# A change to a kernel

A Trainium2 kernel in Tile for eight cores. Each change is traced through the code before it is run; then its result is given, and at the end why.

## The inputs

From the reference program:

~~~python
D_MODEL = 1024
BATCH = 1
SEQ = 512
DEPTH = 2
N_HEADS_A = 4
HEAD_DIM_A = 128
WIDTH_A = N_HEADS_A * HEAD_DIM_A
CONV_A = 4
CHUNK = 64
SSM_WIDTH = 512
SSM_GROUP = 16
N_GROUPS = SSM_WIDTH // SSM_GROUP
SSM_STATE = 64
D_IN_AB = 4 * WIDTH_A + 2 * N_HEADS_A + SSM_WIDTH
D_MIX_AB = WIDTH_A + SSM_WIDTH
POOL_WINDOWS = (2, 4, 8, 16)
POOL_GROUP = D_MODEL // len(POOL_WINDOWS)
MEM_LEN = 256
N_HEADS_X = 4
HEAD_DIM_X = D_MODEL // N_HEADS_X
D_FF = 2816
CONV_FFN = 3
RMS_EPS = 1e-6
N_EVEN = (DEPTH + 1) // 2
N_ODD = DEPTH // 2
kernel_name = "hybrid_deltanet_s5_pool_decoder"
~~~

The reference program's inputs, by name, type and shape, before any split over the cores:

~~~text
x: bfloat16 [1, 512, 1024]
mem: bfloat16 [1, 256, 1024]
norm_mix_g: bfloat16 [2, 1024]
norm_xa_g: bfloat16 [2, 1024]
norm_ffn_g: bfloat16 [2, 1024]
norm_mem_g: bfloat16 [1024]
norm_final_g: bfloat16 [1024]
w_in_ab: bfloat16 [1, 1024, 2568]
conv_qkv_a: bfloat16 [1, 4, 1536]
a_log_a: bfloat16 [1, 4]
dt_bias_a: bfloat16 [1, 4]
onorm_g_a: bfloat16 [1, 128]
ssm_lambda_re: bfloat16 [1, 32, 64]
ssm_lambda_im: bfloat16 [1, 32, 64]
ssm_b_re: bfloat16 [1, 32, 64, 16]
ssm_b_im: bfloat16 [1, 32, 64, 16]
ssm_c_re: bfloat16 [1, 32, 16, 64]
ssm_c_im: bfloat16 [1, 32, 16, 64]
ssm_d: bfloat16 [1, 32, 16]
ssm_log_dt: bfloat16 [1, 32]
w_glu_b: bfloat16 [1, 512, 512]
b_glu_b: bfloat16 [1, 512]
w_out_ab: bfloat16 [1, 1024, 1024]
pool_w: bfloat16 [1, 4, 256, 256]
pool_scale: bfloat16 [1, 1024]
xa_wq: bfloat16 [2, 1024, 1024]
xa_wkv: bfloat16 [2, 1024, 2048]
xa_wo: bfloat16 [2, 1024, 1024]
ffn_w_up: bfloat16 [2, 1024, 5632]
ffn_conv: bfloat16 [2, 3, 5632]
ffn_w_down: bfloat16 [2, 2816, 1024]
~~~

## The kernel

This version passes the check below. Parts that the changes do not touch are left out, as marked.

~~~python
# ... lines 1 to 3 stand in the diff
import ml_dtypes
BF = mybir.dt.bfloat16
F32 = mybir.dt.float32
FR = mybir.dt.float32r
I32 = mybir.dt.int32
AF = mybir.ActivationFunctionType
ALU = mybir.AluOpType
AX = mybir.AxisListType
NPBF = ml_dtypes.bfloat16
NT = 80
HALO = 16
EPS = 1e-6
RG = [list(range(8))]
WINS = (2, 4, 8, 16)
FW = 352
DBG = {}
def input_shard_spec():
    ax = ("core_a", "core_b", "hbm")
    return {
        "ssm_lambda_re": (None, ax, None),
        "ssm_lambda_im": (None, ax, None),
        "ssm_b_re": (None, ax, None, None),
        "ssm_b_im": (None, ax, None, None),
        "ssm_c_re": (None, ax, None, None),
        "ssm_c_im": (None, ax, None, None),
        "ssm_d": (None, ax, None),
        "ssm_log_dt": (None, ax),
        "ffn_w_down": (None, ax, None),
    }
def _consts():
    p = np.arange(128)
    j, i = p[:, None], p[None, :]
    ident = np.eye(128, dtype=np.float32)
    triu = (j <= i).astype(np.float32)
    negm16 = -((j < i) & (j // 8 == i // 8)).astype(np.float32)
    f32pack = np.concatenate([ident, negm16], axis=1).astype(np.float32)
    maskinc = np.where(j <= i, 0.0, -1e30).astype(np.float32)
    mm = []
    for l in (8, 16, 32, 64):
        mm.append(((j // (2 * l) == i // (2 * l)) & (j // l < i // l)).astype(np.float32))
    sgn = np.where(p < 64, 1.0, -1.0).astype(np.float32)[:, None]
    b1 = np.concatenate([ident, np.ones((128, 128), np.float32) / 1024.0, np.ones((128, 128), np.float32), triu], axis=1)
# ... lines 46 to 49 left out
    for r in range(8):
        tok = 64 * r - HALO + np.arange(NT)
        row[r, :NT] = np.where(tok < 0, 1e18, 0.0)
        t2 = 64 * r + np.arange(64)
        for gi, w in enumerate(WINS):
            row[r, NT + gi * 64:NT + (gi + 1) * 64] = 1.0 / np.clip(t2 + 1, 1, w)
    return f32pack, b1.astype(NPBF), b2.astype(NPBF), row
def kernel(tc, ins, outs):
    nc = tc.nc
    out = outs[0]
    V, S, P, T = nc.vector, nc.scalar, nc.gpsimd, nc.tensor
    def dbg(name, ap):
        if name in DBG:
            nc.sync.dma_start(out=DBG[name], in_=ap)
    pid = nc.sync.partition_id()
    head = pid // 2
    other = head * 2 + (pid + 1) % 2
    half = pid % 2
    f32c, b1c, b2c, rowc = _consts()
    cf = nc.inline_tensor(f32c, name="cf32")
    cb1 = nc.inline_tensor(b1c, name="cb1")
    cb2 = nc.inline_tensor(b2c, name="cb2")
    crow = nc.inline_tensor(rowc, name="crow")
    with tc.sbuf_pool(name="sb", bufs=1) as sb, \
            tc.psum_pool(name="ps", bufs=8) as psp:
        def bank(shape, dt=F32):
            return psp.tile(shape, dt, tag="b", name="b", bufs=6)
        def bank2(shape, dt=F32):
            return psp.tile(shape, dt, tag="s", name="s", bufs=2)
        def act_set(after, nxt_name="natural_log_exp_and_others"):
# ... lines 80 to 100 left out
        SD = nc.sync.dma_start
# ... lines 102 to 106 left out
        SD(out=k1[:], in_=cb1[:])
        ident, ones_ms, ones, triub = (k1[:, 128 * n:128 * n + 128] for n in range(4))
# ... lines 109 to 112 left out
        SD(out=gall[0:16, :], in_=ins["norm_mix_g"].rearrange("l (k p) -> (l k) p", p=128))
# ... lines 114 to 121 left out
        SD(out=cvr[0:4, :], in_=cv[:, bass.ds(head * 128 + 512, 128)])
        SD(out=ldt[:], in_=ins["ssm_log_dt"][0:1, :].to_broadcast([128, 4]))
        for hh in range(2):
            q = slice(hh * 64, hh * 64 + 64)
# ... lines 126 to 129 left out
        SD(out=kf[:], in_=cf[:])
# ... lines 131 to 133 left out
        SD(out=ab[:, 0:1], in_=ins["a_log_a"][0:1, bass.ds(head, 1)].to_broadcast([128, 1]), allow_slow_non_contiguous=True)
        SD(out=ab[:, 1:2], in_=ins["dt_bias_a"][0:1, bass.ds(head, 1)].to_broadcast([128, 1]), allow_slow_non_contiguous=True)
        wcol(0, 128, head * 128)
        SD(out=cvr[4:8, :], in_=cv[:, bass.ds(head * 128, 128)])
        SD(out=cvr[8:12, 0:64], in_=cv[:, bass.ds(pid * 64 + 1024, 64)])
        SD(out=cvr[8:12, 64:128], in_=cv[:, bass.ds(other * 64 + 1024, 64)])
        wcol(384, 64, pid * 64 + 2056)
        wcol(448, 64, pid * 64 + 1536)
        wcol(256, 64, pid * 64 + 1024)
        wcol(320, 64, other * 64 + 1024)
        k2 = pl1.tile([128, 128 + 4 * 128], BF, name="k2")
        SD(out=k2[:], in_=cb2[:])
# ... lines 146 to 149 left out
        for hh in range(2):
            q = slice(hh * 64, hh * 64 + 64)
# ... lines 152 to 154 left out
        SD(out=c3[:, 0:64], in_=ins["ssm_c_re"][0].rearrange("g h p -> (g h) p"))
        SD(out=c3[:, 64:128], in_=ins["ssm_c_im"][0].rearrange("g h p -> (g h) p"))
        SD(out=c3[:, 128:192], in_=ins["ssm_c_re"][0].rearrange("g h p -> (g h) p"))
        dcol = plS.tile([16, 4], BF, name="dcol")
        SD(out=dcol[:], in_=ins["ssm_d"][0].rearrange("g h -> h g"), allow_slow_non_contiguous=True)
# ... lines 160 to 164 left out
        def mem_loads():
            for i in range(2):
                SD(out=mt[i][:], in_=ins["mem"][0][i * 128:(i + 1) * 128, :])
            for l in range(2):
                for kv in range(2):
                    SD(out=wkv[l, kv][:], in_=ins["xa_wkv"][l][:, bass.ds(pid * 128 + kv * 1024, 128)].rearrange("(k p) n -> p k n", p=128))
# ... lines 171 to 173 left out
        SD(out=gall[48:56, :], in_=ins["norm_mem_g"].rearrange("(k p) -> k p", p=128))
        onhb = pl1.tile([128, 1], BF, name="onhb")
        SD(out=onhb[64:128, :], in_=ins["onorm_g_a"][0:1, bass.ds(half * 64, 64)].rearrange("o c -> c o"), allow_slow_non_contiguous=True)
# ... lines 177 to 181 left out
        def late_loads():
            SD(out=xw[HALO:NT, :], in_=ins["x"][0][bass.ds(pid * 64, 64), :])
            hp = ((pid + 7) % 8) * 64 + 64 - HALO
            SD(out=xw[0:HALO, :], in_=ins["x"][0][bass.ds(hp, HALO), :])
            for l in range(2):
                for gv in range(2):
                    SD(out=cwr[l][3 * gv:3 * gv + 3, :], in_=ins["ffn_conv"][l][:, bass.ds(pid * FW + gv * 2816, FW)])
            SD(out=mrow[:], in_=crow[bass.ds(pid, 1), 0:NT])
            SD(out=rcf[:].rearrange("p g t -> p (g t)"), in_=crow[bass.ds(pid, 1), NT:NT + 256].to_broadcast([128, 256]))
            SD(out=gfin[:], in_=ins["norm_final_g"].rearrange("(k p) -> k p", p=128))
        def rstd(dst, src, scale, eps, tmp):
            a = S.activation(tmp, src, AF.Ln, scale=scale, bias=eps)
            b = S.activation(dst, tmp, AF.Exp, scale=-0.5)
# ... lines 195 to 198 left out
        ET = mybir.EngineType
        ms = tc.manual_schedule(engines={ET.PE, ET.Activation, ET.DVE, ET.Pool})
        ms.__enter__()
        s4 = lambda n, dt=F32: plS.tile([128, 4], dt, name=n)
        b1_ = lambda ap, n: ap.unsqueeze(2).to_broadcast([128, 4, n])
# ... lines 204 to 240 left out
        def reduce2pi(dst, src, ni, nf_):
            V.tensor_scalar(ni, src, float(1.0 / (2 * np.pi)), None, op0=ALU.mult)
            V.tensor_copy(nf_, ni)
            V.scalar_tensor_tensor(dst, nf_, -C1, src, op0=ALU.mult, op1=ALU.add)
            V.scalar_tensor_tensor(dst, nf_, -C2, dst, op0=ALU.mult, op1=ALU.add)
# ... lines 246 to 251 left out
        def fold(col, n, engs, bufs=1):
            w = plA.tile([128, 8, n], FR, tag=f"wr{n}", name="wr", bufs=bufs)
            st = 8 // len(engs)
            for j, eng in enumerate(engs):
                q = slice(j * st, j * st + st)
                eng.tensor_tensor(w[:, q, :], wz[:, q, col:col + n], gc0[:, q].unsqueeze(2).to_broadcast([128, st, n]), op=ALU.mult)
            return w
        xps = []
        for i in range(4):
            pt = bank([128, 8, 128], BF)
            for k in range(8):
                T.transpose(pt[:, k, :], xt[i][:, k * 128:(k + 1) * 128], ident)
            xps.append(pt)
        pg = bank2([128, 16], BF)
        T.transpose(pg[:], gall[0:16, :], ident[0:16, 0:16])
        def warm(n):
            pw_ = bank2([128, 512])
            for i_ in range(n):
                T.matmul(pw_[:], lhsT=ident, rhs=k1[:], start=True, stop=True)
        warm(3)
        pcv = bank2([128, 4], BF)
        T.transpose(pcv[:], cvr[0:4, :], ident[0:4, 0:4])
# ... lines 274 to 276 left out
        def evx(i, h, eng):
            dst, src_ = xnT[:, 4 * h:4 * h + 4, i * 128:(i + 1) * 128], xps[i][:, 4 * h:4 * h + 4]
            if eng is V:
                V.tensor_copy(dst, src_)
            else:
                S.activation(dst, src_, AF.Copy)
        V.tensor_copy(kr[:, 0:128], ident)
# ... lines 284 to 301 left out
        def mkdiag(n, eng):
            eng.tensor_tensor(diag[:, 4 * n:4 * n + 4, :], ident.unsqueeze(1).to_broadcast([128, 4, 128]),
                              cvc[:, 4 * n:4 * n + 4].unsqueeze(2).to_broadcast([128, 4, 128]), op=ALU.mult)
# ... lines 305 to 310 left out
        P.tensor_tensor(mk[:], b1_(tre[:], 17), kk[:, 64:81].unsqueeze(1).to_broadcast([128, 4, 17]), op=ALU.mult)
        S.activation(mk[:], mk[:], AF.Exp)
        def proj(w):
            p = bank([128, 512])
# ... lines 315 to 325 left out
        def conv(n0, hpd):
            pc = bank([128, 512])
            for t in range(4):
                T.matmul(pc[:], lhsT=diag[:, n0 * 4 + t, :], rhs=hpd[:, t:t + 512], start=(t == 0), stop=(t == 3))
            return pc
        def thalf(src):
            th = pl1.tile([128, 512], F32, tag="th", name="th", bufs=2)
            S.activation(th[:], src[:], AF.Tanh, scale=0.5)
            return th
        def silu2(nm, pc, th):
            s2 = pl1.tile([128, 512], FR, tag="s2_" + nm, name="s2_" + nm)
            V.scalar_tensor_tensor(s2[:], th[:], 1.0, pc[:], op0=ALU.add, op1=ALU.mult)
            return s2
        def tr4(src):
            pt = bank([128, 4, 128])
# ... lines 341 to 343 left out
        def newton(eng, x, scale, eps, nm, n=4, hook=None):
            vv, hv_, aa, yy = (pl1.tile([128, n], F32, name=nm + s_) for s_ in ("v", "h", "a", "y"))
            yi = pl1.tile([128, n], I32, name=nm + "i")
            eng.tensor_scalar(vv[:], x, scale, eps, op0=ALU.mult, op1=ALU.add)
            eng.tensor_scalar(yi[:], vv[:].bitcast(I32), -0.5, 1597463007.0, op0=ALU.mult, op1=ALU.add)
# ... lines 349 to 536 left out
        def outer(dst, pa, xa, pb2, xb, op, eng):
# ... lines 538 to 542 left out
            eng.tensor_tensor(m1[:], pa.unsqueeze(3).to_broadcast(sh4), xa[:].unsqueeze(2).to_broadcast(sh4), op=ALU.mult)
            eng.tensor_tensor(m2[:], pb2.unsqueeze(3).to_broadcast(sh4), xb[:].unsqueeze(2).to_broadcast(sh4), op=ALU.mult)
# ... lines 545 to 553 left out
        for n in range(2):
            T.transpose(pC[:, n, :], c3[:, 64 * n:64 * n + 128], ident[0:64, 0:64])
# ... lines 556 to 566 left out
        def f_gq():
            S.activation(gt[:], pu_[:], AF.Copy)
            st_["thq"] = thalf(pcq)
        def f_s2q():
            st_["q2T"] = silu2("q", pcq, st_["thq"])
        def f_qe():
            V.tensor_tensor(fl(qe), st_["q2T"][:], fl(qe), op=ALU.mult)
        st_ = {}
# ... lines 575 to 579 left out
        def fill(n=1):
            for _ in range(n):
# ... lines 582 to 591 left out
        def f_pv(h):
            if h == 0:
                st_["pvp"] = bank([128, 512])
            for k in range(4 * h, 4 * h + 4):
                T.matmul(st_["pvp"][:], lhsT=wv_[:, k, :], rhs=xnT[:, k, :], start=(k == 0), stop=(k == 7))
        def f_hv():
            st_["hv"] = hpad("v", st_["pvp"])
        def f_cv():
            st_["pcv"] = conv(2, st_["hv"])
            st_["thv"] = thalf(st_["pcv"])
        U8 = pl1.tile([128, 4, 64], FR, name="U8")
        def f_silu_v():
            st_["v2T"] = silu2("v", st_["pcv"], st_["thv"])
            f_close()
        def f_vb():
            pvt = tr4(st_["v2T"])
            V.tensor_tensor(vb[:], pvt[:], bc4(hbeta[:]), op=ALU.mult)
        def f_kbg():
            for c in range(4):
                S.activation(kbg[:, c, :], kb[:, c, :], AF.Copy, scale=egc[:, 0, c:c + 1])
        def f_kd(cs_=range(4)):
            for c in cs_:
                S.activation(kd[:, c, :], khat[:, c, :], AF.Copy, scale=kdc[:, c:c + 1])
        def f_qk():
            pKQ = bank([128, 4, 128])
            for c in range(4):
                T.matmul(pKQ[:, c, :], lhsT=khT[:, c, :], rhs=st_["q2T"][:, c * 128:(c + 1) * 128], start=True, stop=True)
            V.tensor_tensor(QKT[:], pKQ[:], EQ[:], op=ALU.mult)
        def f_sqq():
            st_["sqq"] = pl1.tile([128, 512], BF, tag="sq", name="sq", bufs=2)
            S.activation(st_["sqq"][:], st_["q2T"][:], AF.Square)
        rqs = pl1.tile([128, 4], F32, name="rqs")
        rq2 = pl1.tile([128, 4], F32, name="rq2")
        def f_pqq():
            pqq = bank2([128, 4])
            for c in range(4):
                T.matmul(pqq[:, c:c + 1], lhsT=st_["sqq"][:, c * 128:(c + 1) * 128], rhs=ones[:, 0:1], start=True, stop=True)
            sqs = pl1.tile([128, 4], F32, name="sqs")
            V.tensor_copy(sqs[:], pqq[:])
            st_["sqs"] = sqs
        def f_nq():
            sqs = st_["sqs"]
# ... lines 634 to 640 left out
        def f_gate1():
            thg = pl1.tile([128, 512], F32, tag="th", name="thg", bufs=2)
            S.activation(thg[64:128, :], gt[64:128, :], AF.Tanh, scale=0.5)
            aset(NLE)
            P.tensor_tensor(thg[64:128, :], thg[64:128, :], gt[64:128, :], op=ALU.mult)
            P.tensor_tensor(gs[64:128, :], gs[64:128, :], thg[64:128, :], op=ALU.add)
# ... lines 647 to 663 left out
        def f_gc():
            pg2 = bank2([128, 56], BF)
            T.transpose(pg2[:], gall[:], ident[0:56, 0:56])
# ... lines 667 to 674 left out
        def f_m2():
            rsm = mw["rsm"]
            prm = bank2([128, 2, 128])
            for i in range(2):
                T.matmul(prm[:, i, :], lhsT=rsm[:, i:i + 1].to_broadcast([128, 128]), rhs=identf, start=True, stop=True)
            S.activation(rmb[:], prm[:].rearrange("p a b -> p (a b)"), AF.Copy)
        def f_m3(i, h):
            pt = bank2([128, 4, 128], BF)
            for k in range(4):
                T.transpose(pt[:, k, :], mt[i][:, (4 * h + k) * 128:(4 * h + k + 1) * 128], ident)
            S.activation(mw["memT"][:, 4 * h:4 * h + 4, i * 128:(i + 1) * 128], pt[:], AF.Copy)
        wkrs = {}
        def f_close():
            cmA.__exit__(None, None, None)
# ... lines 689 to 694 left out
        def f_wkr(l, kv, eng):
            dst = mw["k", l][:] if kv == 0 else mw["v"][:, :, l, :]
            eng.tensor_tensor(dst, wkv[l, kv][:], gc[:, 6, :].unsqueeze(2).to_broadcast([128, 8, 128]), op=ALU.mult)
        def f_k(l, h):
            if h == 0:
                st_["pk"] = bank2([128, 256])
            for k in range(2 * h, 2 * h + 2):
                T.matmul(st_["pk"][:], lhsT=mw["k", l][:, k, :], rhs=mw["memT"][:, k, :], start=(k == 0), stop=(k == 7))
            if h == 3:
                V.tensor_tensor(ksh[:, l, :], st_["pk"][:], rmb[:], op=ALU.mult)
        def f_v(m, h):
            if h == 0:
                st_["pv"] = bank2([128, 2, 128])
            p_ = st_["pv"]
            for k in range(4 * h, 4 * h + 4):
                T.matmul(p_[:], lhsT=mw["memT"][:, k, m * 128:(m + 1) * 128], rhs=mw["v"][:, k], start=(k == 0), stop=(k == 7))
            if h:
                S.activation(vsh[:, :, m * 128:(m + 1) * 128], p_[:], AF.Copy, scale=mw["rsm"][:, m:m + 1])
        dgs = []
        gf = sb.tile([128, 8], F32, name="gf")
        x0 = sb.tile([128, 8, NT], BF, name="x0")
        FT = [(0, 128), (128, 128), (256, 96)]
        def f_misc():
            for l in range(2):
                pw_ = bank2([128, 3, 6], BF)
                for j, (o_, w_) in enumerate(FT):
                    T.transpose(pw_[0:w_, j, :], cwr[l][:, o_:o_ + w_], ident[0:6, 0:6])
                cc_ = sb.tile([128, 3, 6], F32, name=f"cc{l}")
                V.tensor_copy(cc_[:, 0:2], pw_[:, 0:2])
                V.tensor_copy(cc_[0:96, 2], pw_[0:96, 2])
                dgs.append(cc_)
            pgf = bank2([128, 8], BF)
            T.transpose(pgf[:], gfin[:], ident[0:8, 0:8])
            V.tensor_copy(gf[:], pgf[:])
            px = bank2([128, 8, NT], BF)
            for k in range(8):
                T.transpose(px[:, k, :], xw[:, k * 128:(k + 1) * 128], ident[0:NT, 0:NT])
            gate[0] = S.activation(x0[:], px[:], AF.Copy)
# ... lines 733 to 736 left out
        yT = pl1.tile([64, 8, 64], FR, name="yT")
# ... lines 738 to 740 left out
        def o_O0():
            outer(O0[:].rearrange("p g (t h) -> p g t h", t=9), pr[:, :, 0:9], CX, pi[:, :, 0:9], CS, ALU.add, P)
        def o_W(n, eng):
            if n == 0:
                outer(W[:, 0], pr[:, :, 9:17], BX, pi[:, :, 9:17], BS, ALU.add, eng)
# ... lines 746 to 751 left out
        def angW():
# ... lines 753 to 756 left out
            bp = lambda a_: a_.unsqueeze(3).to_broadcast(sh4)
            bx = lambda a_: a_[:].unsqueeze(2).to_broadcast(sh4)
            V.tensor_scalar(h8[:], hr[:], 8.0, None, op0=ALU.mult)
            reduce2pi(h8[:], h8[:], ni_[:], nf[:])
            V.tensor_tensor(a64, b1_(h8[:], 64), kk[:, 0:64].unsqueeze(1).to_broadcast([128, 4, 64]), op=ALU.mult)
# ... lines 762 to 765 left out
            V.scalar_tensor_tensor(a64, nfa, -C1, a64, op0=ALU.mult, op1=ALU.add)
            V.scalar_tensor_tensor(a64, nfa, -C2, a64, op0=ALU.mult, op1=ALU.add)
            V.tensor_tensor(W[:, 0], m1[:], m2[:], op=ALU.add)
        def f_sin():
            S.activation(sT, a64, AF.Sin)
            S.activation(a64, a64, AF.Abs)
            S.activation(cT, a64, AF.Sin, scale=-1.0, bias=halfpi[:])
        dI = plS.tile([16, 4, 16], F32, name="dI")
        P.tensor_tensor(dI[:], ident[0:16, 0:16].unsqueeze(1).to_broadcast([16, 4, 16]), dcol[:].unsqueeze(2).to_broadcast([16, 4, 16]), op=ALU.mult)
        def f_kp():
# ... lines 776 to 778 left out
            S.activation(Kp[:, :, 128:256], pK[:], AF.Copy)
            P.tensor_tensor(Kp[:, :, 128:144], Kp[:, :, 128:144], dI[:], op=ALU.add)
            for t in range(8):
                SD(out=Tm[16 * t:16 * t + 16].bitcast(F32), in_=Kp[:, :, 128 - 16 * t:256 - 16 * t].bitcast(F32))
        def f_wt(n):
# ... lines 784 to 786 left out
            S.activation(WT[:, n], pWt[:], AF.Copy)
# ... lines 788 to 793 left out
        def f_scan():
            V.tensor_tensor(za[:], za[:], zb[:], op=ALU.add)
            V.tensor_tensor_scan(f2(zz), f2(RH), f2(za), 0.0, ALU.mult, ALU.add)
            zc = st_["zc"] = pl1.tile([128, 2, 4, 64], FR, name="zc")
# ... lines 798 to 800 left out
        def f_py(g2):
            zc = st_["zc"]
            if g2 == 0:
                st_["pY"] = bank2([128, 4, 64])
            pY = st_["pY"]
# ... lines 806 to 809 left out
            if g2 == 3:
                ysq = st_["ysq"] = pl1.tile([128, 4, 64], F32, tag="za", name="ysq")
                yy_ = st_["ysb"] = pl1.tile([128, 4, 64], F32, name="ysb")
                S.activation(ysq[:], pY[:], AF.Square)
                S.activation(yy_[:], pY[:], AF.Copy)
        GS = float(-2 * np.sqrt(2 / np.pi))
        def g1a():
            ysq = st_["ysq"]
            V.tensor_scalar(ysq[:], ysq[:], 0.044715, 1.0, op0=ALU.mult, op1=ALU.add)
            V.tensor_tensor(ysq[:], ysq[:], st_["ysb"][:], op=ALU.mult)
            V.tensor_scalar(ysq[:], ysq[:], -27.0, None, op0=ALU.max)
        def g1b(n):
            if n == 0:
                st_["yth"] = pl1.tile([128, 4, 64], F32, tag="zb", name="yth")
                S.activation(st_["yth"][:], st_["ysq"][:], AF.Exp, scale=GS)
            elif n == 1:
                S.activation(st_["yth"][:], st_["yth"][:], AF.Ln, bias=1.0)
            else:
                S.activation(st_["yth"][:], st_["yth"][:], AF.Exp, scale=-1.0)
                V.scalar_tensor_tensor(y2[:], st_["yth"][:], 2.0, st_["ysb"][:], op0=ALU.mult, op1=ALU.mult)
                ydr = drp.tile([8, 16, 4, 64], F32, name="ydr")
                SD(out=ydr[:].rearrange("t h g c -> (t h) g c"), in_=y2[:].bitcast(F32))
                for g in range(4):
                    SD(out=yT[16 * g:16 * g + 16].bitcast(F32), in_=ydr[:][:, :, g, :].rearrange("t h c -> h t c"))
        def f_yt():
            yv = yT[:].rearrange("p t (s c) -> p s c t", c=8)
            dv = lambda a_, d0, d1, s0: send[0:64, s0:8, a_, d0:d1].rearrange("p s (c t) -> p s c t", t=8)
            yh = yv[:, 0:7, 6:8, :]
            S.activation(dv(0, 0, 16, 1), yh, AF.Copy)
            V.tensor_copy(dv(0, 16, 80, 0), yv)
            P.tensor_tensor(dv(1, 0, 16, 1), yh, dv(0, 0, 16, 1), op=ALU.subtract)
            V.tensor_tensor(dv(1, 16, 80, 0), yv, dv(0, 16, 80, 0), op=ALU.subtract)
        def wins(rows, slots, eng):
            for s_ in slots:
                w_ = yfull[rows, 64 * s_:64 * s_ + NT]
                eng.tensor_copy(send[rows, s_, 0, :], w_)
                eng.tensor_tensor(send[rows, s_, 1, :], w_, send[rows, s_, 0, :], op=ALU.subtract)
# ... lines 847 to 860 left out
        def mkmt(l):
            Mts[l] = mw["plC"].tile([128, 4, 128], FR, tag="Mt", name=f"Mt{l}", bufs=4)
            P.tensor_tensor(Mts[l][:], B[:], mmask[l].unsqueeze(1).to_broadcast([128, 4, 128]), op=ALU.mult)
        o_O0()
        o_W(1, P)
        for c in C4:
            pp = bank([128, 2, 128])
            T.matmul(pp[:, 0, :], lhsT=NN[c][:, 1, :], rhs=NN[c][:, 0, :], start=True, stop=True)
            T.matmul(pp[:, 1, :], lhsT=NN[c][:, 0, :], rhs=NN[c][:, 1, :], start=True, stop=True)
            S.activation(PZ[c][:, :, 0, :], pp[:], AF.Copy)
            slot(f"A{c}")
        QQ = NN
        for c in C4:
            pq2 = bank([128, 2, 2, 128])
            for sd in range(2):
                T.matmul(pq2[:, sd], lhsT=PZ[c][:, 1 - sd, 0, :], rhs=PZ[c][:, sd], start=True, stop=True)
            S.activation(QQ[c][:], pq2[:, :, 0, :], AF.Copy)
            V.tensor_tensor(ZZ[c], pq2[:, :, 1, :], ZZ[c], op=ALU.add)
            slot(f"B{c}")
        for c in C4:
            pz = bank([128, 2, 128])
            for sd in range(2):
                T.matmul(pz[:, sd, :], lhsT=QQ[c][:, 1 - sd, :], rhs=ZZ[c][:, sd, :], start=True, stop=True)
            V.tensor_tensor(ZZ[c], pz[:], ZZ[c], op=ALU.add)
# ... lines 885 to 889 left out
        for l in range(4):
            for c in C4:
                pu = bank([128, 512])
                if c == 0:
                    T.matmul(pu[:], lhsT=ident, rhs=k1[:], start=True, stop=True)
                pu = pu[:, 0:128]
                T.matmul(pu, lhsT=Mts[l][:, c, :], rhs=ZZ[c][:, 0, :], start=True, stop=True)
                S.activation(UU[c][:], pu, AF.Copy, scale=-1.0)
                slot(f"{l}U{c}")
            for c in C4:
                pz = bank([128, 4, 128])
                if c == 0:
                    T.matmul(pz[:].rearrange("p a b -> p (a b)"), lhsT=ident, rhs=k1[:], start=True, stop=True)
# ... lines 903 to 905 left out
                q = slice(0, 2) if l < 3 else slice(1, 2)
                V.tensor_tensor(ZZ[c][:, q, :], pz[:, q, :], ZZ[c][:, q, :], op=ALU.add)
# ... lines 908 to 921 left out
        to = pl1.tile([128, 4], F32, name="to")
        Sbs = [None] * 5
        vns, pos, ons = [], [None] * 4, [None] * 4
        def pv_x(c):
            pvns[c] = bank([128, 128])
# ... lines 927 to 929 left out
        def f_vn(c):
            vn = pl1.tile([128, 128], FR, tag="vn", name="vn", bufs=2)
            S.activation(vn[:], pvns[c][:], AF.Copy)
            vns.append(vn)
        def f_S(c):
            pS_ = bank([128, 128])
# ... lines 936 to 939 left out
            else:
                V.scalar_tensor_tensor(Sf2[:], Sbs[c][:], egc[:, 1, c:c + 1], pS_[:], op0=ALU.mult, op1=ALU.add)
            Sbs[c + 1] = Sf2
        def f_o(c):
            pos[c] = bank([128, 128])
# ... lines 945 to 950 left out
        def f_ln(c):
            S.activation(to[:, c:c + 1], so[:, c:c + 1], AF.Ln, scale=rq2[:, c:c + 1], bias=epst[:])
        def f_on(c, ln=True):
            if ln:
                f_ln(c)
            S.activation(to[:, c:c + 1], to[:, c:c + 1], AF.Exp, scale=-0.5)
            ons[c] = pl1.tile([128, 64], FR, tag="on", name="on", bufs=2)
            V.tensor_scalar(ons[c][:], pos[c][:, 0:64], to[:, c:c + 1], rqs[:, c:c + 1], op0=ALU.mult, op1=ALU.mult)
        def f_out(c):
            pon = bank([128, 128])
            T.matmul(pon[64:128, :], lhsT=ons[c][:], rhs=identr, start=True, stop=True)
            V.tensor_tensor(yfull[64:128, HALO + 128 * c:HALO + 128 * c + 128], pon[64:128], gs[64:128, 128 * c:128 * c + 128], op=ALU.mult)
            wins(slice(64, 128), (2 * c,), V)
            wins(slice(64, 128), (2 * c + 1,), P if c else V)
        pv_x(0)
        for c in range(1, 4):
            pW = bank([128, 128])
# ... lines 968 to 970 left out
            S.activation(nWT[c][:], pW[:], AF.Copy, scale=-1.0)
# ... lines 972 to 996 left out
        f_vn(3)
        f_jo(2)
        f_on(1)
        f_m2()
        f_o(3)
        fill()
        f_on(2)
        f_out(1)
        f_jo(3)
        f_on(3)
        fill(100)
        f_v(0, 0)
        f_out(2)
        f_out(3)
        f_v(0, 1)
        f_yt()
        f_v(1, 0)
        f_v(1, 1)
        f_misc()
        aset(EXP)
        pzs = []
        for hh in range(2):
            pzs.append(bank([64, 4, NT]))
# ... lines 1020 to 1024 left out
        mw["cmC"].__exit__(None, None, None)
        mw["cmK"].__exit__(None, None, None)
        ms.__exit__(None, None, None)
        mix = sb.tile([128, 8, 2, NT], BF, name="mix")
        with tc.collective(replica_groups=RG, shared_outs=[mix[:]], sems=1) as cc:
            (r_,) = cc.sems
            inc = cc.remote_dma_broadcast_einops(mix[:].rearrange("p r a t -> p r (a t)"), send[:].rearrange("p r a t -> p r (a t)"),
                                                 remote_sem=r_, rearrange="R p S f -> S p R f")
            cc.wait_inc(r_, inc, acquire=[mix[:]])
        cmX.__exit__(None, None, None)
        cmS.__exit__(None, None, None)
        cmP1.__exit__(None, None, None)
        cmDr.__exit__(None, None, None)
        cm2, pl2 = open_pool("pl2")
        wq0 = load_sq("xa_wq", 0)
        kva = []
        def gather_kv(l):
            ka = pl2.tile([128, 8, 256], FR, name=f"ka{l}")
            va = pl2.tile([128, 8, 256], BF, name=f"va{l}")
            with tc.collective(replica_groups=RG, shared_outs=[ka[:], va[:]], sems=2) as cc:
                r1, r2 = cc.sems
                i1 = cc.remote_dma_broadcast_einops(ka[:], ksh[:, l], remote_sem=r1, repeat="R p f -> S p R f")
                i2 = cc.remote_dma_broadcast_einops(va[:], vsh[:, l], remote_sem=r2, repeat="R p f -> S p R f")
                cc.wait_inc(r1, i1, acquire=[ka[:]])
                cc.wait_inc(r2, i2, acquire=[va[:]])
            kva.append((ka, va))
        gather_kv(0)
        wups, wdns = [], []
        def load_ffn(l):
            u = pl2.tile([128, 8, 2 * FW], BF, tag="wup", name=f"wup{l}")
            for gv in range(2):
                SDg(out=u[:, :, gv * FW:(gv + 1) * FW],
                   in_=ins["ffn_w_up"][l][:, bass.ds(pid * FW + gv * 2816, FW)].rearrange("(k p) n -> p k n", p=128))
# ... lines 1058 to 1060 left out
            wups.append(u)
            wdns.append(d)
        ms2 = tc.manual_schedule(engines={ET.PE, ET.Activation, ET.DVE, ET.Pool})
        ms2.__enter__()
        H4 = [slice(0, 4), slice(4, 8)]
        def warm(n):
            pw_ = bank([128, 512])
            for i_ in range(n):
                T.matmul(pw_[:], lhsT=ident, rhs=k1[:], start=True, stop=True)
# ... lines 1070 to 1075 left out
        def lin2(w, hi, lo, n):
            p0, p1 = bank([128, 4, n]), bank([128, 4, n])
# ... lines 1078 to 1085 left out
        def add_half(xnew, pp, xo, hh, lo, n):
            return V.tensor_tensor(xnew[:, H4[hh], :], pp[:], xo[:, H4[hh], lo:lo + n], op=ALU.add)
# ... lines 1088 to 1093 left out
        for hh in range(2):
            V.tensor_tensor(ysum[:, H4[hh], :], mix[0:64, H4[hh], 0, :], mix[0:64, H4[hh], 1, :], op=ALU.add)
        for hh in range(2):
# ... lines 1097 to 1099 left out
                sc = (hh * 4 + s_) * 64
                for r in range(8):
                    T.matmul(pz_[:, s_, :], lhsT=wglu[:, r, sc:sc + 64], rhs=mix[0:64, r, 0, :], start=False, stop=(r == 7 and s_ == 3))
            S.activation(sig[:, q, :], pz_[:], AF.Tanh, scale=0.25)
            V.scalar_tensor_tensor(ysum[:, q, :], sig[:, q, :], 1.0, ysum[:, q, :], op0=ALU.add, op1=ALU.mult)
            S.activation(mx[0:64, 0, q, :], ysum[:, q, :], AF.Copy, scale=0.25)
            V.scalar_tensor_tensor(mx[0:64, 1, q, :], ysum[:, q, :], 0.25, mx[0:64, 0, q, :], op0=ALU.mult, op1=ALU.subtract)
        aset(NLE)
# ... lines 1108 to 1115 stand in the diff
        hb = pl2.tile([128, 6, 514], BF, name="hb")
        P.memset(hb[:, :, 0:2], 0.0)
        dgt = [mk_dg(0)]
        def xattn(x, n, l, wq, wo, gcol, name, adds, after_q=None):
            sq = pl2.tile([128, 8, NT], BF, tag="nsq", name="nsq", bufs=1)
            xg = pl2.tile([128, 8, NT], F32, tag="xgf", name="xgf", bufs=1)
            hi = pl2.tile([128, 8, NT], BF, tag="hi", name="hi", bufs=1)
            lo = pl2.tile([128, 8, NT], BF, tag="lo", name="lo", bufs=1)
            for hh in range(2):
                q = H4[hh]
                adds[hh]()
                gb = gcol[:, q].unsqueeze(2).to_broadcast([128, 4, n])
# ... lines 1128 to 1131 left out
            if l == 0:
                dgt.append(mk_dg(1))
            pm = bank([NT, 1])
# ... lines 1135 to 1138 left out
            S.activation(qT[:, 0:4, 0:n], pq_[0][:], AF.Copy)
# ... lines 1140 to 1143 left out
            rt = pl2.tile([NT, 2], F32, tag="rt", name="rt", bufs=2)
            rstd(rt[0:n, 0:1], pm[0:n, :], 1.0, epst[0:n], rt[0:n, 1:2])
            V.tensor_scalar(rt[0:n, 0:1], rt[0:n, 0:1], 1.0 / 16, None, op0=ALU.mult)
# ... lines 1147 to 1151 left out
            Q2 = [slice(0, 2), slice(2, 4)]
            psss = []
            for hh in range(2):
                pss = bank([NT, 2, 256])
# ... lines 1156 to 1160 left out
                psss.append(pss)
                V.tensor_reduce(nmx[0:n, Q2[hh]], pss[0:n], axis=AX.X, op=ALU.max, negate=True)
                V.tensor_scalar(nmx[0:n, Q2[hh]], nmx[0:n, Q2[hh]], rt[0:n, 0:1], None, op0=ALU.mult)
                for h2 in range(2):
                    h = hh * 2 + h2
                    S.activation(pex[0:n, h, :], pss[0:n, h2, :], AF.Exp, scale=rt[0:n, 0:1], bias=nmx[0:n, h:h + 1], accum_out=sm[0:n, h:h + 1])
            warm(6)
            ptr = bank([128, 8, NT], BF)
# ... lines 1169 to 1175 left out
            def ptrans(hh):
                for h2 in range(2):
                    h = hh * 2 + h2
                    for m in range(2):
                        T.transpose(ptr[:, h * 2 + m, 0:n], pex[0:n, h, m * 128:(m + 1) * 128], ident[0:n, 0:n])
# ... lines 1181 to 1185 left out
            for hh in range(2):
# ... lines 1187 to 1189 left out
                po = bank([128, 4, n])
# ... lines 1191 to 1196 left out
                S.activation(oT[:, H4[hh], 0:n], po[:], AF.Copy)
# ... lines 1198 to 1202 left out
        def norm(x, adds, n, lo, gcol, mask=None, nwarm=0):
            sq = pl2.tile([128, 8, NT], BF, tag="nsq", name="nsq", bufs=1)
            xg = pl2.tile([128, 8, NT], BF, tag="nxg", name="nxg", bufs=1)
            pm = bank([128, n])
# ... lines 1207 to 1209 left out
            for hh in range(2):
# ... lines 1211 to 1216 left out
                P.tensor_tensor(xg[:, q, 0:n], xs[:, q, :], gcol[:, q].unsqueeze(2).to_broadcast([128, 4, n]), op=ALU.mult)
# ... lines 1218 to 1223 left out
            for hh in range(2):
                V.tensor_tensor(xn_[:, H4[hh], :], xg[:, H4[hh], 0:n], rb_[:, 0:n].unsqueeze(1).to_broadcast([128, 4, n]), op=ALU.mult)
            return xn_[:]
        lw = {}
        def mid_loads():
# ... lines 1229 to 1231 left out
            SDg(out=psc[:], in_=ins["pool_scale"][0:1, :].to_broadcast([128, 1024]))
# ... lines 1233 to 1235 left out
            P.tensor_tensor(poolw[:].rearrange("p (g k) e -> p g k e", k=2), poolw[:].rearrange("p (g k) e -> p g k e", k=2),
                            psc[:].rearrange("p (g e) -> p g e", g=4).unsqueeze(2).to_broadcast([128, 4, 2, 256]), op=ALU.mult)
            P.tensor_scalar(npw[:], poolw[:], -1.0, None, op0=ALU.mult)
        def ffn(xn_, l, nsend):
# ... lines 1240 to 1242 left out
            with tc.collective(replica_groups=RG, shared_outs=[xa[:]], sems=2) as cc:
                incs = []
                for h in range(2):
                    incs.append(cc.remote_dma_broadcast_einops(
                        xa[:, h].rearrange("p r k t -> p r (k t)"), xn_[:, 4 * h:4 * h + 4, :].rearrange("p k t -> p (k t)"),
                        remote_sem=cc.sems[h], repeat="R p f -> S p R f"))
                for h in range(2):
# ... lines 1250 to 1255 stand in the diff
                for f, (j, gv) in enumerate(tiles):
                    o_, w_ = FT[j]
                    for k in range(4):
                        ui_ = T.matmul(pus[f][0:w_, :], lhsT=u[:, 4 * h + k, gv * FW + o_:gv * FW + o_ + w_], rhs=xa[:, h, :, k, :],
                                       start=(h == 0 and k == 0), stop=(h == 1 and k == 3))
                    if h == 1:
                        if gv == 0:
# ... lines 1263 to 1283 stand in the diff
            aset(NLE)
            snd = pl2.tile([128, 2, 8, 4, nsend], BF, tag="snd", name="snd")
            rcv = pl2.tile([128, 2, 8, 4, nsend], BF, tag="rcv", name="rcv")
            if h0:
                P.memset(snd[:, :, 0, :, 0:h0], 0.0)
            pds = [bank2([128, 512]), bank2([128, 512]), bank([128, 512]), bank([128, 512])]
            def dmm(m, j):
                w_ = FT[j][1]
                T.matmul(pds[m][:], lhsT=d[0:w_, j, m * 128:(m + 1) * 128], rhs=hT[0:w_, j, :], start=(j == 0), stop=(j == 2))
            def evac(m):
                pv_ = pds[m][:].rearrange("p (s t) -> p s t", t=64)
                dst = snd[:, m // 4, :, m % 4, :]
                cp = (lambda o_, i_: S.activation(o_, i_, AF.Copy)) if m % 2 == 0 else V.tensor_copy
                if m == 7:
                    cp(dst[:, 4:8, h0:nsend], pv_[:, 4:8])
                    S.activation(dst[:, 0:4, h0:nsend], pv_[:, 0:4], AF.Copy)
# ... lines 1300 to 1309 left out
            pds += [bank([128, 512]) for _ in range(4)]
# ... lines 1311 to 1314 left out
            with tc.collective(replica_groups=RG, shared_outs=[rcv[:]], sems=2) as cc:
                incs = []
                for h in range(2):
                    incs.append(cc.remote_dma_broadcast_einops(
                        rcv[:, h].rearrange("p r m t -> p r (m t)"), snd[:, h].rearrange("p s m t -> p s (m t)"),
                        remote_sem=cc.sems[h], rearrange="R p S f -> S p R f"))
                for h in range(2):
                    cc.wait_inc(cc.sems[h], incs[h], acquire=[rcv[:, h]])
            warm(WARM[1])
            prs = []
            for h in range(2):
                if h:
                    warm(3)
                pr_ = bank([128, 4, nsend])
                for r in range(8):
                    T.matmul(pr_[:].rearrange("p m t -> p (m t)"), lhsT=ident, rhs=rcv[:, h, r].rearrange("p m t -> p (m t)"), start=(r == 0), stop=(r == 7))
                prs.append(pr_)
            return prs
        WARM = (8, 5)
        def radd(xnew, prs, xo, n, lo):
            def f(hh):
                return V.scalar_tensor_tensor(xnew[:, H4[hh], :], prs[hh][:], 0.5, xo[:, H4[hh], lo:lo + n], op0=ALU.mult, op1=ALU.add)
# ... lines 1337 to 1365 left out
        s_c = pl2.tile([128, 4, n3], BF, tag="pc", name="pc", bufs=1)
        s_d = pl2.tile([128, 2, n3], BF, tag="pd", name="pd", bufs=1)
        pooled = pl2.tile([128, 8, 64], BF, tag="pooled", name="pooled", bufs=1)
        def pavg(eng, gi, src):
            eng.tensor_tensor(pooled[:, 2 * gi:2 * gi + 2, :], src[:, :, 16:n3],
                              rcf[:, gi, :].unsqueeze(1).to_broadcast([128, 2, 64]), op=ALU.mult)
        pps = [bank([128, 4, 64]) for _ in range(2)]
# ... lines 1373 to 1378 left out
        for hh in range(2):
            pmm(hh, npw, xp[:, :, 16:n3], True, False)
        V.tensor_tensor(s_a[:, :, 1:n3], xp[:, :, 1:n3], xp[:, :, 0:n3 - 1], op=ALU.add)
        V.tensor_tensor(s_b[:, :, 3:n3], s_a[:, 2:8, 3:n3], s_a[:, 2:8, 1:n3 - 2], op=ALU.add)
        pavg(P, 0, s_a[:, 0:2])
        V.tensor_tensor(s_c[:, :, 7:n3], s_b[:, 2:6, 7:n3], s_b[:, 2:6, 3:n3 - 4], op=ALU.add)
        pavg(P, 1, s_b[:, 0:2])
        V.tensor_tensor(s_d[:, :, 15:n3], s_c[:, 2:4, 15:n3], s_c[:, 2:4, 7:n3 - 8], op=ALU.add)
        pavg(V, 2, s_c[:, 0:2])
        pavg(V, 3, s_d[:, 0:2])
        for hh in range(2):
# ... lines 1390 to 1399 left out
        pm = bank([128, 1])
        pyo = bank([128, 4, 128], BF)
        for hh in range(2):
            q = H4[hh]
            fa(hh)
            S.activation(sq[:, q, 0:64], x6[:, q, :], AF.Square)
            V.tensor_tensor(xg[:, q, :], x6[:, q, :], gf[:, q].unsqueeze(2).to_broadcast([128, 4, 64]), op=ALU.mult)
        for o_ in (0, 64):
            for k in range(8):
                T.matmul(pm[o_:o_ + 64, :], lhsT=sq[:, k, 0:64], rhs=ones_ms[:, 0:1], start=(k == 0), stop=(k == 7))
        for k in range(8):
            T.transpose(pyo[(k // 4) * 64:(k // 4) * 64 + 64, k % 4, :], xg[:, k, :], ident)
        rt = pl2.tile([128, 2], F32, name="rto")
        rstd(rt[:, 0:1], pm[:], 1.0, epst[:], rt[:, 1:2])
        yo = pl2.tile([128, 512], BF, name="yo")
        yf = pyo[:].rearrange("p a b -> p (a b)")
# ... lines 1416 to 1429 stand in the diff
        cm2.__exit__(None, None, None)
~~~

## The check

Each version is built for the chip and then run in the instruction-level simulator with its race detector on. The run must end, and the outputs must be finite and agree with the reference within bounds. A version can fail by a data race, a semaphore race, a deadlock, NaN or inf, wrong values, a read of memory that it has not written, or a refusal by the build. The simulator fills memory that was never written with NaN and refuses most reads of bytes that still belong to an earlier tile. Tile gives a tile its slot at its first write; tiles of one tag take their slots in the order in which the code first writes them, while other ready work may be reordered; a deadlock over slots is found when the kernel is built. The race detector takes semaphore waits and drains, with what follows from them, as order. Queue order serves between TensorE's matmuls and transposes, except in the row-tile case below; on another engine it does not order a compute instruction's write after an earlier compute instruction's read, whatever the distance. It also counts as data races, when nothing orders them, two engines on one PSUM bank and 32-partition quadrant, reads included; two matmuls from different row tiles of one tiling mode into one bank and quadrant; and two Pool instructions in which different Q7 cores both read or both write the same 16 partitions, the cores being counted from each operand's start partition. A wait on an engine's compute instruction covers its earlier compute instructions. Most reads of SBUF or PSUM bytes last written under another tensor's name are refused, padding included.

## Change 1, to the kernel above

~~~diff
--- before.py
+++ after.py
@@ -1,3 +1,4 @@
+from concourse.replica_groups import get_cc_xor_peer_info
 from concourse import mybir
 import concourse.bass as bass
 import numpy as np
@@ -1108,8 +1109,8 @@
         def mk_dg(l):
             cc_ = dgs[l]
             dg = pl2.tile([128, 3, 6, 128], BF, tag=f"dg{l}", name=f"dg{l}")
-            P.tensor_tensor(dg[:, 0:2], ident.unsqueeze(1).unsqueeze(1).to_broadcast([128, 2, 6, 128]),
-                            cc_[:, 0:2].unsqueeze(3).to_broadcast([128, 2, 6, 128]), op=ALU.mult)
+            P.tensor_tensor(dg[:, 1], ident.unsqueeze(1).to_broadcast([128, 6, 128]),
+                            cc_[:, 1].unsqueeze(2).to_broadcast([128, 6, 128]), op=ALU.mult)
             P.tensor_tensor(dg[0:96, 2], ident[0:96].unsqueeze(1).to_broadcast([96, 6, 128]),
                             cc_[0:96, 2].unsqueeze(2).to_broadcast([96, 6, 128]), op=ALU.mult)
             return dg
@@ -1250,6 +1251,19 @@
                     cc.wait_inc(cc.sems[h], incs[h], acquire=[xa[:, h]])
             warm(WARM[0])
             u, d, dg = wups[l], wdns[l], dgt[l]
+            cw = dgs[l]
+            cvs = [pl2.tile([128, 512], F32, tag="cva", name="cva", bufs=2) for _ in range(2)]
+            def tap(gv, t):
+                w_, src_ = cw[:, 0, 3 * gv + t:3 * gv + t + 1], hb[:, gv, t:t + 512]
+                if t == 0:
+                    S.activation(cvs[gv][:], src_, AF.Copy, scale=w_)
+                else:
+                    V.scalar_tensor_tensor(cvs[gv][:], src_, w_, cvs[gv][:], op0=ALU.mult, op1=ALU.add)
+            ths = {}
+            def gate_tanh(j, pc):
+                w_ = FT[j][1]
+                ths[j] = pl2.tile([128, 512], BF, tag="fth", name="fth", bufs=2)
+                S.activation(ths[j][0:w_], pc[0:w_, :], AF.Tanh, scale=0.5)
             pus = [bank([128, 512]) for _ in range(6)]
             tiles = [(j, gv) for j in range(3) for gv in range(2)]
             for h in range(2):
@@ -1263,21 +1277,35 @@
                             S.activation(hb[0:w_, f, 2:514], pus[f][0:w_, :], AF.Copy)
                         else:
                             V.tensor_copy(hb[0:w_, f, 2:514], pus[f][0:w_, :])
+                        if f == 0:
+                            tap(0, 0)
+                        elif f == 1:
+                            tap(0, 1)
+                            tap(0, 2)
+                        elif f == 2:
+                            tap(1, 0)
+                            gate_tanh(0, cvs[0])
+                        elif f == 3:
+                            tap(1, 1)
+                            tap(1, 2)
                     if h == 0 and l == 0 and f == 0:
                         gate[0] = ui_
                         mid_loads()
             hT = pl2.tile([128, 3, 512], BF, tag="hT", name="hT")
             for j in range(3):
                 w_ = FT[j][1]
-                pcs = []
-                for gv in range(2):
-                    f = 2 * j + gv
-                    pc = bank([128, 512])
-                    for t in range(3):
-                        T.matmul(pc[0:w_, :], lhsT=dg[0:w_, j, 3 * gv + t, 0:w_], rhs=hb[0:w_, f, t:t + 512], start=(t == 0), stop=(t == 2))
-                    pcs.append(pc)
-                th_ = pl2.tile([128, 512], BF, tag="fth", name="fth", bufs=2)
-                S.activation(th_[0:w_], pcs[0][0:w_, :], AF.Tanh, scale=0.5)
+                if j == 0:
+                    pcs = cvs
+                else:
+                    pcs = []
+                    for gv in range(2):
+                        f = 2 * j + gv
+                        pc = bank([128, 512])
+                        for t in range(3):
+                            T.matmul(pc[0:w_, :], lhsT=dg[0:w_, j, 3 * gv + t, 0:w_], rhs=hb[0:w_, f, t:t + 512], start=(t == 0), stop=(t == 2))
+                        pcs.append(pc)
+                    gate_tanh(j, pcs[0])
+                th_ = ths[j]
                 sg = pl2.tile([128, 512], BF, tag="fsg", name="fsg", bufs=2)
                 V.scalar_tensor_tensor(sg[0:w_], th_[0:w_], 1.0, pcs[0][0:w_, :], op0=ALU.add, op1=ALU.mult)
                 V.tensor_tensor(hT[0:w_, j, :], sg[0:w_], pcs[1][0:w_, :], op=ALU.mult)
@@ -1416,14 +1444,18 @@
         V.tensor_scalar(yo[0:64], yf[0:64], rt[0:64, 0:1], None, op0=ALU.mult)
         S.activation(yo[64:128], yf[64:128], AF.Copy, scale=rt[64:128, 0:1])
         ya = pl2.tile([128, 8, 512], BF, tag="xa", name="ya")
+        ms2.__exit__(None, None, None)
         with tc.collective(replica_groups=RG, shared_outs=[ya[:]], sems=2) as cc:
-            incs = []
-            for hh in range(2):
-                q = slice(64 * hh, 64 * hh + 64)
-                incs.append(cc.remote_dma_broadcast_einops(ya[q], yo[q], remote_sem=cc.sems[hh], repeat="R p f -> S p R f"))
-            for hh in range(2):
-                cc.wait_inc(cc.sems[hh], incs[hh], acquire=[ya[64 * hh:64 * hh + 64]])
-        ms2.__exit__(None, None, None)
+            for arm in tc.SwitchCoreId([ET.Pool], n=128):
+                rank = arm.logical % 8
+                to = get_cc_xor_peer_info(arm.logical, rank)
+                for hh in range(2):
+                    q = slice(64 * hh, 64 * hh + 64)
+                    cc.remote_dma(ya[q, rank], yo[q], remote_sem=cc.sems[hh], pid=to.peer_pid, routing_id=to.peer_routing_id, dma_engine_mask=to.peer_dma_mask)
+                if rank == 0:
+                    n_in = sum(bin(get_cc_xor_peer_info(arm.logical + r, r).peer_dma_mask).count("1") for r in range(8))
+                    for hh in range(2):
+                        cc.wait_inc(cc.sems[hh], n_in, acquire=[ya[64 * hh:64 * hh + 64]])
         for hh in range(2):
             eng = nc.sync if hh == 0 else nc.scalar
             eng.dma_start(out=out[0].rearrange("(r t) (h c) -> h t r c", h=2, r=8)[hh], in_=ya[hh * 64:(hh + 1) * 64])
~~~

### Trace

1. The hunks in order.
   - An import of `get_cc_xor_peer_info`.
   - `mk_dg`: the Pool write of `dg[:, 0:2]` shrinks to `dg[:, 1]`. The write of `dg[0:96, 2]` stays.
   - `ffn`, before the up matmuls: new tag `cva` (two F32 [128, 512] tiles), `tap` on ScalarE and VectorE, and `gate_tanh` on tag `fth`.
   - `ffn`, the evacuation loop: the taps follow f = 0..3 of h == 1.
   - `ffn`, the gate loop: j = 0 takes `cvs` in place of PSUM banks; j = 1, 2 keep the matmuls.
   - Tail: `ms2.__exit__` moves before the last collective. The two `remote_dma_broadcast_einops` into `ya` become `SwitchCoreId` arms with `cc.remote_dma`, and the wait stands under `if rank == 0`.

2. `mk_dg`: does anything still read the unwritten `dg[:, 0]`? The gate loop reads `dg[0:w_, j, 3 * gv + t, 0:w_]` only in the `else` branch, so j is 1 or 2. For j = 2, w_ = 96, and `dg[0:96, 2]` is written. The operand `ident.unsqueeze(1).to_broadcast([128, 6, 128])` against `cc_[:, 1].unsqueeze(2)` has the shape of `dg[:, 1]`, [128, 6, 128]. All three are in SBUF, which Pool may use. This closes.

3. Tap scalars: `cw = dgs[l]` is `cc_`, F32 [128, 3, 6] in pool `sb`, filled in `f_misc` by `V.tensor_copy(cc_[:, 0:2], pw_[:, 0:2])`. `cw[:, 0, 3 * gv + t:3 * gv + t + 1]` is [128, 1] and covers columns 0 to 5. FT[0] is (0, 128), so all 128 partitions of row 0 are valid. The Trainium skill allows a [P, 1] scalar on VectorE and a per-partition scale on ScalarE. `sb` is still open at both calls of `ffn`.

4. Tap order, by hand for h == 1.
   - f = 0 (j 0, gv 0): ScalarE writes `hb[0:128, 0, 2:514]`. Then `tap(0, 0)` reads `hb[:, 0, 0:512]`; columns 0 and 1 come from `P.memset(hb[:, :, 0:2], 0.0)`.
   - f = 1: VectorE writes `hb[:, 1, 2:514]`, then `tap(0, 1)` and `tap(0, 2)` read `hb[:, 0, 1:513]` and `hb[:, 0, 2:514]`. Both fit in 514.
   - f = 2: `tap(1, 0)` reads `hb[:, 1, 0:512]`, written at f = 1, and `gate_tanh(0, cvs[0])` follows both accumulating taps.
   - f = 3: `tap(1, 1)` and `tap(1, 2)` finish gv = 1.
   - f = 4, 5: no tap.
   Each sum is w0·h[t] + w1·h[t+1] + w2·h[t+2], which is what the three diagonal matmuls accumulated. The weight is now F32 instead of a BF diagonal, so values move only by rounding.

5. In-place accumulation: `V.scalar_tensor_tensor(cvs[gv][:], src_, w_, cvs[gv][:], ...)` has output and second input at the same bytes, element for element. Can a two-port mode upset it? The skill rules out two-port modes where two tensors occupy both read ports. All operands start at partition 0, so no quadrant mismatch arises. Between the two accumulating taps there is a same-engine read after write; these are ordinary Tile accesses and Tile places the semaphores.

6. Slots: `cva` has bufs=2. In l = 0, gv 0 is first written at f = 0 and gv 1 at f = 2. In l = 1 the first write of gv 0 waits for the gate and product reads of l = 0, which do not depend on l = 1. `fth` has bufs=2: j = 0 is written at f = 2, j = 1 and j = 2 in the gate loop. j = 2 waits for the read of j = 0 in `sg`, issued earlier. No cycle. On PSUM, j = 0 no longer takes two `b` banks; `pus` still takes six, and j = 1 needs two of them after evacuation, which is issued before. Growth is 2 × 2048 bytes per partition in `pl2`. The pool total cannot be formed from the printed lines.

7. Gate loop: `pcs = cvs`, and `pcs[0][0:w_, :]` with w_ = 128 is a tile slice, as a bank was. `hT[0:w_, j, :]` is unchanged. `ths[0]` exists before j = 0. This part closes.

8. Tail, destinations. `rank = arm.logical % 8` and `to = get_cc_xor_peer_info(arm.logical, rank)`. The name and the two arguments read as the peer at logical XOR rank. Logical 0: 0 ^ 0 = 0. Logical 3: 3 ^ 3 = 0. Logical 7: 7 ^ 7 = 0. Every core thus sends to the first core of the group. The wait agrees: only `if rank == 0` waits, and `n_in` sums the mask bits from `arm.logical + r` with XOR r for r = 0..7, eight senders into core 0.

9. Who then writes `ya` on core 0? `ya[q, rank]` is [64, 512], as is `yo[q]`. Eight ranks and two halves fill [128, 8, 512] there, and the two semaphores are separate per half. Whether the mask count equals the increments of `remote_dma` depends on the builder; the Trainium skill does not say for this call.

10. Who writes `ya` on cores 1 to 7? The old broadcast with `repeat="R p f -> S p R f"` reached every core. In the new code no arm names any destination but core 0. On cores 1 to 7 nothing remote or local writes `ya`, and no wait runs there.

11. Is `ya` read there? The lines after the collective are outside the arms and have no core condition: `eng.dma_start(out=out[0]..., in_=ya[hh * 64:(hh + 1) * 64])` for hh = 0 (sync) and hh = 1 (scalar). They run on all eight cores. On core 5, for example, hh = 0 reads `ya[0:64]`, all 8 × 512 × 2 = 8192 bytes per partition.

12. What do those bytes hold? `ya` carries tag "xa" of `pl2`. `xa` is indexed `xa[:, h, :, k, :]` with 2 × 8 × 4 × 64 columns in BF, if the token count is 64, so 8192 bytes, the same size. In a shared slot, cores 1 to 7 still hold bytes last written under the name of an earlier `xa`. In a slot never used before they are unwritten. Either way the read is one the check refuses. It could be harmless only if those cores did not execute the out DMA, and no printed line says so.

13. Other tail risks. Moving `ms2.__exit__` ahead of the collective takes no compute away from the schedule, since `yo` is written before it. A build refusal of the switch form, or a mismatch of `n_in`, is possible, but rests on unseen builder behaviour.

14. Weighing: the FFN taps close on order, shape and slots. The tail leaves `ya` unwritten on seven cores whose out DMAs read it on every schedule. The expected first failure is a refused read of bytes that still belong to an earlier tile or were never written, ahead of any possible count or build trouble.

Verdict before the run: it reads memory that it has not written, or goes out of bounds (chance of passing: 13 in 100).

### Result

The version read memory that it had not written, or went out of bounds.

~~~text
concourse.bass_interp.WorkerFailure: Worker process crashed during simulation: 2 (exit code 1), 3 (exit code 1), 6 (exit code 1)
Worker 2 raised RuntimeError: Attempt to read data for sbuf tensor ya_2727 (id: 331) accessed memory that's potentially conflicting with
- xa_2491 (line 1242, id: 314)
(The other workers' errors are in this exception's `raised`, and on stderr.)
~~~

## Trying a fix

Steps 10 to 12 found this: worker 2's message names the read of `ya_2727` over bytes of `xa_2491`, written at line 1242. Every rank sent only to core 0. The stores of `out` stay on every core, so each core must receive all eight slices.

~~~diff
--- before.py
+++ after.py
@@ -1449,12 +1449,12 @@
             for arm in tc.SwitchCoreId([ET.Pool], n=128):
                 rank = arm.logical % 8
-                to = get_cc_xor_peer_info(arm.logical, rank)
                 for hh in range(2):
                     q = slice(64 * hh, 64 * hh + 64)
-                    cc.remote_dma(ya[q, rank], yo[q], remote_sem=cc.sems[hh], pid=to.peer_pid, routing_id=to.peer_routing_id, dma_engine_mask=to.peer_dma_mask)
-                if rank == 0:
-                    n_in = sum(bin(get_cc_xor_peer_info(arm.logical + r, r).peer_dma_mask).count("1") for r in range(8))
-                    for hh in range(2):
-                        cc.wait_inc(cc.sems[hh], n_in, acquire=[ya[64 * hh:64 * hh + 64]])
+                    for r in range(8):
+                        to = get_cc_xor_peer_info(arm.logical, r)
+                        cc.remote_dma(ya[q, rank], yo[q], remote_sem=cc.sems[hh], pid=to.peer_pid, routing_id=to.peer_routing_id, dma_engine_mask=to.peer_dma_mask)
+                n_in = sum(bin(get_cc_xor_peer_info(arm.logical ^ r, r).peer_dma_mask).count("1") for r in range(8))
+                for hh in range(2):
+                    cc.wait_inc(cc.sems[hh], n_in, acquire=[ya[64 * hh:64 * hh + 64]])
         for hh in range(2):
             eng = nc.sync if hh == 0 else nc.scalar
~~~

For each XOR distance r, every rank fills its own slice on one peer. Eight distances therefore write all of `ya` on every core, and both halves are awaited there before the stores. The arms grow from 2 sends to 16 each. The main risks are that size in the build, and a mask count that differs from the real increments, which the first fault may have hidden. The taps look sound, so a pass is somewhat likelier than not. Chance of passing: 62 in 100.

The patched version was refused by the build.

~~~text
(Matmult: I-1145)Source Kernel "test_kernel:timed_kernel"File "kernel.py",line 962 [INTERNAL_ERROR] [NCC_IXCG864] ISA check failed - Please open a support ticket at https:/issues/new. You may also be able to obtain more information using the 'XLA_IR_DEBUG' and 'XLA_HLO_DEBUG' environment variables.
~~~

### A second try, on top of the first

The run shows no refused read of `ya`, but a build refusal need not have reached that point, so the first patch is neither confirmed nor refuted. The new message names a Matmult, I-1145, at line 962. By the printed line numbers plus the added import, that is the matmul of `f_out` into `pon[64:128, :]`. Its operands are float32r, its stationary `ons[c]` has 64 columns, and its output starts at partition 64, hence column tile 64. The Trainium skill's PSUM page says that float32r matmuls force col_grp to 0xf, all four column groups. That mask beside an output starting at 64 is the likely reason for the refusal, although the line is unchanged and why it was accepted before is not shown. A repair has to supply 128 stationary columns and an output from partition 0. Rows 64 to 127 then keep their values.

~~~diff
--- before.py
+++ after.py
@@ -956,9 +956,9 @@
                 f_ln(c)
             S.activation(to[:, c:c + 1], to[:, c:c + 1], AF.Exp, scale=-0.5)
-            ons[c] = pl1.tile([128, 64], FR, tag="on", name="on", bufs=2)
-            V.tensor_scalar(ons[c][:], pos[c][:, 0:64], to[:, c:c + 1], rqs[:, c:c + 1], op0=ALU.mult, op1=ALU.mult)
+            ons[c] = pl1.tile([128, 2, 64], FR, tag="on", name="on", bufs=2)
+            V.tensor_scalar(ons[c][:], pos[c][:, 0:64].unsqueeze(1).to_broadcast([128, 2, 64]), to[:, c:c + 1], rqs[:, c:c + 1], op0=ALU.mult, op1=ALU.mult)
         def f_out(c):
             pon = bank([128, 128])
-            T.matmul(pon[64:128, :], lhsT=ons[c][:], rhs=identr, start=True, stop=True)
+            T.matmul(pon[:], lhsT=ons[c][:].rearrange("p a b -> p (a b)"), rhs=identr, start=True, stop=True)
             V.tensor_tensor(yfull[64:128, HALO + 128 * c:HALO + 128 * c + 128], pon[64:128], gs[64:128, 128 * c:128 * c + 128], op=ALU.mult)
             wins(slice(64, 128), (2 * c,), V)
~~~

The matmul now fills the whole array, and its upper 64 output rows equal the old ones, so the reads of `pon[64:128]` are unchanged. Tag `on` grows by 2 × 256 bytes per partition, in a pool whose total is not printed. Since the refused line was unchanged, the reason may lie elsewhere, in the enlarged arms for instance, and a left-out matmul of the same form could be refused next. That weighs against a pass. Chance of passing: 27 in 100.

The patched version passed the check.

The pass confirms that eight sends per rank and half fill `ya` on every core, with the mask count matching; no chip ran it. The tail's gather on one core is given up. The first try's "written at line 1242" goes beyond the message, which does not call that line a write; it is a left-out line before the collective that fills `xa`. "A repair has to supply 128 stationary columns" is unproven: the unedited kernel passes with 64 at partition 64. Float32r for `identr`, and so the col_grp reason, rests on left-out lines. No run tested the `ons` hunk without the larger arms.

## Why change 1 failed

The deciding rule is the check's own: most reads of bytes last written under another tensor's name are refused. Before the change, `repeat="R p f -> S p R f"` pushed every sender's slice to every receiver, so the stores found `ya` full on each core. With the gather, those stores did not hang on cores 1 to 7: `cc.wait_inc` only announces a count, a dependent after the join waits for the largest over the arms, and the join pads the others up to it. The wait was met there without data.

The build's refusal is a second matter. What the runs bear out is narrow: the form with 128 stationary columns and the output from partition 0 was accepted. Since the narrower form stands in the passing kernel too, no general ban on it follows, and what made it refused in this build stays open.

On a chip (not run), by the code, cores 1 to 7 would store stale activations to their `out`.

The trace in hindsight. Steps 10 to 12 decided it.

Step 8, "only `if rank == 0` waits", is false: as called here, `wait_inc` executes nothing. Step 10, "no wait runs there", is false too: the out DMAs follow the join and wait on every core, with the count padded on cores 1 to 7.

The message settles step 12's alternative in favour of an earlier `xa`. The pass of the patched version answers step 13's doubt about the switch form, which was built and run, and supports step 9's mask count for sends to all eight peers. It also shows that step 6's pool total, which rested on left-out lines, fits.

To carry over. When a broadcast is replaced by sends addressed per core, list for each core who writes the receive buffer, and compare that with the cores on which unconditional code after the collective reads it. A satisfied count after the join does not show that data arrived on a padded arm.
